# A change to a kernel

A Trainium2 kernel in Tile for eight cores. Each change is traced through the code before it is run; then its result is given, and at the end why.

## The inputs

From the reference program:

~~~python
D_MODEL = 1024
BATCH = 1
SEQ = 512
DEPTH = 2
GRID_W = 64
CTX_LEN = 256
MLA_HEADS = 8
MLA_Q_RANK = 256
MLA_KV_RANK = 128
MLA_NOPE = 64
MLA_ROPE = 32
MLA_V = 64
MLA_QK = MLA_NOPE + MLA_ROPE
MLA_W = MLA_HEADS * MLA_V
SWA_HEADS = 8
SWA_KV_HEADS = 2
SWA_DIM = 64
SWA_W = SWA_HEADS * SWA_DIM
WINDOW = 128
DIFF_HEADS = 4
DIFF_DIM = 64
DIFF_W = DIFF_HEADS * 2 * DIFF_DIM
D_FF = 4 * D_MODEL
N_MOD = 6
Q_BLOCK = 128
ROPE_BASE = 10000.0
EPS = 1e-6
NEG_INF = -1e30
MLA_SCALE = MLA_QK ** -0.5
SWA_SCALE = SWA_DIM ** -0.5
DIFF_SCALE = DIFF_DIM ** -0.5
IN_SPLITS = (MLA_Q_RANK, MLA_KV_RANK, MLA_ROPE,
             SWA_HEADS * SWA_DIM, SWA_KV_HEADS * SWA_DIM, SWA_KV_HEADS * SWA_DIM,
             DIFF_W, DIFF_W, DIFF_W,
             D_MODEL, D_MODEL, D_MODEL)
IN_COLS = sum(IN_SPLITS)
kernel_name = "hybrid_dit_mla_swa_diff_prefix"
~~~

The reference program's inputs, by name, type and shape, before any split over the cores:

~~~text
x: bfloat16 [1, 512, 1024]
c: bfloat16 [1, 1024]
ctx: bfloat16 [1, 256, 1024]
c_ctx: bfloat16 [1024]
w_mod: bfloat16 [2, 1024, 6144]
b_mod: bfloat16 [2, 6144]
g_norm_attn: bfloat16 [2, 1024]
g_norm_mlp: bfloat16 [2, 1024]
w_in: bfloat16 [2, 1024, 5792]
g_q_lora: bfloat16 [2, 256]
w_uq: bfloat16 [2, 256, 768]
g_kv_lora: bfloat16 [2, 128]
w_ukv: bfloat16 [2, 128, 1024]
g_mla_q: bfloat16 [2, 96]
g_mla_k: bfloat16 [2, 96]
w_up_mla: bfloat16 [2, 512, 1024]
g_swa_q: bfloat16 [2, 64]
g_swa_k: bfloat16 [2, 64]
swa_sink: bfloat16 [2, 8]
w_up_swa: bfloat16 [2, 512, 1024]
g_diff_q: bfloat16 [2, 64]
g_diff_k: bfloat16 [2, 64]
lambda_q1: bfloat16 [2, 64]
lambda_k1: bfloat16 [2, 64]
lambda_q2: bfloat16 [2, 64]
lambda_k2: bfloat16 [2, 64]
g_diff_sub: bfloat16 [2, 128]
w_up_diff: bfloat16 [2, 512, 1024]
w_o: bfloat16 [2, 1024, 1024]
w_mlp_in: bfloat16 [2, 1024, 4096]
w_mlp_out: bfloat16 [2, 4096, 1024]
~~~

## The kernel

This version passes the check below. Parts that the changes do not touch are left out, as marked.

~~~python
import math
import ml_dtypes
import numpy as np
import concourse.bass as bass
from concourse import mybir
from concourse.replica_groups import get_cc_xor_peer_info
BF = mybir.dt.bfloat16
FH = mybir.dt.float16
F32 = mybir.dt.float32
I32 = mybir.dt.int32
AF = mybir.ActivationFunctionType
ALU = mybir.AluOpType
AX = mybir.AxisListType
AXES = ("core_a", "core_b", "hbm")
GRP = [list(range(8))]
EPS = 1e-6
P = 128
CH = ((0, 1), (2, 4), (3, 5))
SLOT = {0: 0, 1: 1, 2: 2, 4: 3, 3: 4, 5: 5}
def input_shard_spec():
    g = ("core_a", "core_b")
    return {
# ... lines 23 to 36 left out
def _rope_np():
    pos = np.arange(512)
    row, col = (pos // 64).astype(np.float64), (pos % 64).astype(np.float64)
    def tab(rot):
        half = rot // 2
        f = 10000.0 ** (-np.arange(0, half, 2) / half)
        n = len(f)
        ar, ac = row[:, None] * f, col[:, None] * f
        C = np.concatenate([np.cos(ar), np.cos(ar), np.cos(ac), np.cos(ac)], 1)
        S = np.concatenate([-np.sin(ar), np.sin(ar), -np.sin(ac), np.sin(ac)], 1)
        return C, S
# ... lines 48 to 51 left out
def _mask_np():
    out = np.zeros((2, 128, 768), np.float32)
    for half in range(2):
        q = half * 256 + np.arange(256)
        k = half * 128 + np.arange(384)
        m = np.where(np.abs(q[:, None] - k[None, :]) > 128, np.float32(-1e30), np.float32(0))
        m = m.reshape(2, 128, 3, 128)
        if half:
            m = m[:, :, [1, 2, 0]]
        out[half] = m.reshape(2, 128, 384).transpose(1, 0, 2).reshape(128, 768)
    return out
def kernel(tc, ins, outs):
    from contextlib import ExitStack
    with ExitStack() as st:
        K(tc, ins, outs, st).run()
class K:
    def __init__(self, tc, ins, outs, st):
        self.tc, self.nc, self.ins, self.out = tc, tc.nc, ins, outs[0]
        self.w = st.enter_context(tc.sbuf_pool(name="w", bufs=1))
        self.sb = st.enter_context(tc.sbuf_pool(name="sb", bufs=2))
        self.ps = st.enter_context(tc.psum_pool(name="ps", bufs=2))
        self.uid = 0
    def T(self, shape, dt, tag, bufs=None, pool=None):
        self.uid += 1
        kw = {} if bufs is None else {"bufs": bufs}
        return (pool or self.sb).tile(shape, dt, name=f"{tag}_{self.uid}", tag=tag, **kw)
    def E(self, shape, dt):
        return self.T(shape, dt, "E", bufs=10)
    def C(self, shape, dt, name):
        return self.w.tile(shape, dt, name=name, tag=name)
    def PS(self, shape=(P, 512), dt=F32):
        self.uid += 1
        return self.ps.tile(list(shape), dt, name=f"ps_{self.uid}", tag="mm", bufs=2)
    def PS2(self):
        self.uid += 1
        return self.ps.tile([P, 1024], F32, name=f"pb_{self.uid}", tag="S", bufs=3)
    def after(self, dma, inst):
        self.tc.add_manual_dep(dma.ins, inst.ins.name,
                               mybir.DependencyInfo(mybir.DependencyClass.Sync, mybir.DependencyReason.DATA),
                               reason="load order")
    def load(self, out, in_, eng=None):
        d = (eng or self.nc.sync).dma_start(out, in_)
        if self.gate is not None:
            self.after(d, self.gate)
        return d
    def rsqrt(self, ss, n, scale, tag):
        nc = self.nc
        v = self.T([P, n], F32, "rsv" + tag)
        nc.vector.tensor_scalar(v[:], ss, scale, EPS, ALU.mult, ALU.add)
        return self.rsqrt0(v, n, tag)
    def rsqrt0(self, v, n, tag):
        nc = self.nc
        y = self.T([P, n], F32, "rsy" + tag)
        t = self.T([P, n], F32, "rst" + tag)
        v = v[:, 0:n]
        nc.vector.tensor_scalar(y[:].bitcast(I32), v.bitcast(I32), -0.5, float(0x5F3759DF), ALU.mult, ALU.add)
        for _ in range(2):
            nc.vector.tensor_tensor(t[:], y[:], y[:], ALU.mult)
            nc.vector.scalar_tensor_tensor(t[:], t[:], -0.5, v, ALU.mult, ALU.mult)
            nc.vector.scalar_tensor_tensor(y[:], t[:], 1.5, y[:], ALU.add, ALU.mult)
        return y
    def ag(self, out_ap, in_ap, pattern, stream, kind="repeat"):
        with self.tc.collective(replica_groups=GRP, shared_outs=[out_ap], sems=1, stream=stream) as cc:
            inc = cc.remote_dma_broadcast_einops(out_ap, in_ap, remote_sem=cc.sems[0], **{kind: pattern})
            cc.wait_inc(cc.sems[0], inc, acquire=[out_ap])
            return cc.triggers[-1]
    def run(self):
        nc, tc, ins = self.nc, self.tc, self.ins
        self.pid = pid = nc.partition_id()
        self.half = pid % 2
# ... lines 122 to 124 left out
        self.idb = self.C([P, P], BF, "idb")
        self.idh = self.C([P, P], FH, "idh")
        self.idf = self.C([P, P], F32, "idf")
# ... lines 128 to 132 left out
        self.ones = self.C([P, 1], BF, "ones")
# ... lines 134 to 147 left out
        self.wm, self.win, self.lora = [{}, {}], {}, {}
        self.wu, self.wo, self.w1, self.w2, self.tb = {}, {}, {}, {}, {}
# ... lines 150 to 154 left out
        s2 = self.C([P, 2, 8], F32, "cs2")
# ... lines 156 to 166 left out
        self.xT = self.C([P, 768], F32, "xT")
# ... lines 168 to 172 left out
        vp = self.PS((P, 1024), BF)
        nc.tensor.transpose(vp[:, 0:16], vec[:], self.idb[0:16, 0:16])
        self.vecT = self.C([P, 16], F32, "vecT")
        nc.vector.tensor_copy(self.vecT[:], vp[:, 0:16])
        rs0 = self.norm_rs(st0)
        m0 = self.mod_part(0, (1, 0))
        A1 = self.scale_col(m0[1], self.vecT[:, 12:13], "A1")
        H = [self.norm_send(c * 256, 256, A1, m0[0], True, f"h{c}", self.spread(rs0, 2 * c, 2, True)) for c in range(3)]
        g1 = self.g_stats
        self.load_wk(0, first=True)
        self.load_gains()
        self.gate = g1
        self.rope = self.C([P, 2, 192], F32, "rope")
        self.load(self.rope[:], rope_d[:, bass.ds(self.half * 2, 2), :], nc.scalar)
        self.load_wk(0, first=False)
        self.load_lora(0)
        self.persist()
        self.layer0(H)
    def load_mod(self, l, js):
        for j in js:
            t = self.T([P, 8, 128], BF, "wm", bufs=3, pool=self.w)
            src = self.ins["w_mod"][l].rearrange("(p k) c -> p k c", k=8)
            self.load(t[:], src[:, :, bass.ds(self.pid * 128 + j * 1024, 128)])
            self.wm[l][j] = t
    def wsrc(self, l):
        return self.ins["w_in"][l].rearrange("(k p) c -> p k c", p=P)
    def load_wk(self, l, first=None):
        g, kvh, src = self.g, self.kvh, self.wsrc(l)
        if first is not False:
            self.win[l, "k"] = self.T([P, 8, 544], BF, "wk", bufs=1, pool=self.w)
            self.load(self.win[l, "k"][:, :, 0:128], src[:, :, 256:384])
        if first:
            return
        W = self.win[l, "k"]
        for d, n, s in ((128, 64, bass.ds(kvh * 64 + 928, 64)), (192, 128, bass.ds(g * 128 + 1696, 128)),
                        (320, 32, slice(384, 416)), (352, 64, bass.ds(kvh * 64 + 1056, 64)),
                        (416, 128, bass.ds(g * 128 + 2208, 128))):
            self.load(W[:, :, d:d + n], src[:, :, s])
    def load_wq(self, l):
        g, src = self.g, self.wsrc(l)
        W = self.win[l, "q"] = self.T([P, 8, 512], BF, "wq", bufs=1, pool=self.w)
        for d, n, s in ((0, 256, slice(0, 256)), (256, 128, bass.ds(g * 128 + 416, 128)),
                        (384, 128, bass.ds(g * 128 + 1184, 128))):
            self.load(W[:, :, d:d + n], src[:, :, s])
    def load_wg(self, l):
        src = self.wsrc(l)
        W = self.win[l, "g"] = self.T([P, 8, 384], BF, "wg", bufs=1, pool=self.w)
        for b in range(3):
            self.load(W[:, :, b * 128:(b + 1) * 128], src[:, :, bass.ds(self.pid * 128 + 2720 + b * 1024, 128)])
    def load_lora(self, l):
        ins = self.ins
        uq = self.T([P, 2, 192], BF, "uqb", bufs=1)
        self.load(uq[:], ins["w_uq"][l].rearrange("(k p) c -> p k c", p=P))
        gq = self.T([P, 2], BF, "gqb")
        self.load(gq[:], ins["g_q_lora"][l].rearrange("(k p) -> p k", p=P))
        uk = self.T([P, 256], BF, "ukb", bufs=1)
        self.load(uk[:], ins["w_ukv"][l])
        gk = self.T([P, 1], BF, "gkb")
        self.load(gk[:], ins["g_kv_lora"][l].rearrange("(p o) -> p o", o=1))
        self.lora[l] = (uq, gq, uk, gk)
    def load_gains(self):
        nc, ins = self.nc, self.ins
        self.gain = {}
        for n in ("g_swa_k", "g_diff_k", "g_mla_k", "g_mla_q", "g_swa_q", "g_diff_q",
                  "lambda_q1", "lambda_k1", "lambda_q2", "lambda_k2"):
            d = ins[n].shape[1]
            t = self.C([P, 2, d], BF, "v_" + n)
            self.load(t[:], ins[n].rearrange("l d -> (l d)").partition_broadcast(P).rearrange("p (l d) -> p l d", l=2), nc.scalar)
            self.gain[n] = t
        self.sinkb = self.C([P, 2, 2], BF, "sinkb")
        self.load(self.sinkb[:], ins["swa_sink"].rearrange("l d -> (l d)").partition_broadcast(P).rearrange("p (l d) -> p l d", l=2), nc.scalar)
        self.gsubb = self.C([P, 2], BF, "gsubb")
        self.load(self.gsubb[:], ins["g_diff_sub"].rearrange("l p -> p l"), nc.scalar)
    def load_merge(self, l):
        ins = self.ins
        wu = self.wu[l] = self.T([P, 12, 128], BF, "wu", bufs=1, pool=self.w)
        for b, n in enumerate(("w_up_mla", "w_up_swa", "w_up_diff")):
            self.load(wu[:, b * 4:(b + 1) * 4, :], ins[n][l].rearrange("(k p) c -> p k c", p=P))
        wo = self.wo[l] = self.T([P, 8, 128], BF, "wo", bufs=1, pool=self.w)
        self.load(wo[:], ins["w_o"][l].rearrange("(k p) c -> p k c", p=P))
    def load_mlp(self, l):
        ins = self.ins
        s1 = ins["w_mlp_in"][l].rearrange("(k p) c -> p k c", p=P)
        s2 = ins["w_mlp_out"][l].rearrange("(k p) c -> p k c", p=P)
        self.w1[l], self.w2[l] = [], []
        for i in range(2):
            t = self.E([P, 8, 256], BF)
            self.load(t[:], s1[:, :, i * 256:(i + 1) * 256])
            self.w1[l].append(t)
        for i in range(2):
            t = self.E([P, 2, 1024], BF)
            self.load(t[:], s2[:, i * 2:i * 2 + 2, :])
            self.w2[l].append(t)
    def persist(self):
        nc, C = self.nc, self.C
        self.kv = C([P, 6, 1600], FH, "kv")
        for i in range(3):
            nc.gpsimd.memset(self.kv[:, i, :], 0.0)
        self.qA = C([P, 4, 384], FH, "qA")
        self.qM = C([96, 2, 2, 384], FH, "qM")
    def kA(self, h, rows=P):
        return self.kv[0:rows, :, h * 128:(h + 1) * 128]
    def kB(self, h):
        return self.kv[0:64, :, 960 + h * 128:960 + (h + 1) * 128]
    def kM(self, s, h):
        o = (384 if s == 0 else 1344) + h * 128
        return self.kv[0:96, :, o:o + 128]
    def sv(self, j):
        return self.kv[:, j, 640:704]
    def dv(self, j):
        return self.kv[:, j, 704:832]
    def mv(self, j, h):
        return self.kv[:, j, 832 + h * 64:896 + h * 64]
    def swap(self, l, c):
        w = 1600 if l == 0 else 960
        src, dst = self.kv[:, c, 0:w], self.kv[:, 3 + c, 0:w]
        with self.tc.collective(replica_groups=GRP, shared_outs=[dst], sems=1, stream=f"k{c}") as cc:
            for arm in self.tc.SwitchCoreId([mybir.EngineType.Pool], n=256):
                peer = get_cc_xor_peer_info(arm.logical % 128, 1, node_id_4=arm.node_id_4)
                cc.remote_dma(dst, src, remote_sem=cc.sems[0], pid=peer.peer_pid, routing_id=peer.peer_routing_id,
                              dma_engine_mask=peer.peer_dma_mask)
            cc.wait_inc(cc.sems[0], 16, acquire=[dst])
    def tables(self, l):
# ... lines 296 to 299 left out
        G = self.gain
        tb = self.tb[l] = {"dt": dt}
# ... lines 302 to 316 left out
        gm = self.T([P, 2, 2, 96], F32, "gm", bufs=1)
# ... lines 318 to 328 left out
        mkt = self.T([P, 2, 2, 32], F32, "mkt", bufs=1)
# ... lines 330 to 355 left out
        pr = self.E([P, 2, 64], F32)
# ... lines 357 to 371 left out
        tb.update(gk=gk, gq=gq, gm=gm, kt=kt, qt=qt, mkt=mkt, mqt=mqt, uq=uq, uk=uk, lam=lam, gsub=gsub, sink=sink, nsink=nsink)
    def mod_part(self, l, js):
        nc = self.nc
        ps = self.PS()
        for n, j in enumerate(js):
            for k in range(8):
                nc.tensor.matmul(ps[:, n * 4:n * 4 + 4], lhsT=self.wm[l][j][:, k, :], rhs=self.cT[:, k, :],
                                 start=(k == 0), stop=(k == 7))
        r = {}
        for n, j in enumerate(js):
            t = self.T([P, 2], F32, f"mod{j}")
            nc.vector.tensor_scalar(t[:], ps[:, n * 4:n * 4 + 2], self.vecT[:, l * 6 + j:l * 6 + j + 1], None, ALU.add)
            nc.vector.tensor_tensor(t[:], t[:], ps[:, n * 4 + 2:n * 4 + 4], ALU.add)
            r[j] = t
        return r
    def scale_col(self, sc, gcol, tag):
        t = self.T([P, 2], F32, tag)
        self.nc.vector.tensor_scalar(t[:], sc[:], 1.0, gcol, ALU.add, ALU.mult)
        return t
    def norm_stats(self, t0, n, st):
        nc = self.nc
        nb = n // 128
        sq = self.T([P, n], BF, "msum")
        nc.scalar.activation(sq[:], self.xT[:, t0:t0 + n], AF.Square)
        ps = self.PS()
        for b in range(nb):
            nc.tensor.matmul(ps[:, b:b + 1], lhsT=sq[:, b * 128:(b + 1) * 128], rhs=self.ones[:], start=True, stop=True)
        ssl = self.T([P, nb], F32, f"ssl{nb}")
        nc.vector.tensor_copy(ssl[:], ps[:, 0:nb])
        return self.stats_send(ssl, n, st)
    def stats_send(self, ssl, n, st):
        nb = n // 128
        ssa = self.T([P, 8, nb], F32, f"ssa{nb}")
        self.g_ss = self.ag(ssa[:], ssl[:], "R p f -> S p R f", st)
        return ssa, n
    def norm_rs(self, st):
        nc = self.nc
        ssa, n = st
        nb = n // 128
        ss = self.T([P, nb], F32, f"sst{nb}")
        self.g_stats = nc.vector.tensor_reduce(ss[:], ssa[:].rearrange("p r b -> p b r"), AX.X, ALU.add)
        return self.rsqrt(ss[:], nb, 1.0 / 1024, f"n{nb}")
    def spread(self, rs, b0, nb, big=False):
        pb = self.PS2() if big else self.PS()
        for b in range(nb):
            self.nc.tensor.matmul(pb[:, b * 128:(b + 1) * 128], lhsT=rs[:, b0 + b:b0 + b + 1].to_broadcast([P, 128]), rhs=self.idf[:],
                                  start=True, stop=True)
        return pb
    def norm_recv(self, st):
        return self.spread(self.norm_rs(st), 0, st[1] // 128)
    def norm_send(self, t0, n, A, sh, split, st, pb):
        nc = self.nc
        col = 1 if t0 == 0 else 0
        t = self.T([P, 256], F32, "f256", bufs=3)
        nc.vector.scalar_tensor_tensor(t[:], self.xT[:, t0:t0 + n], A[:, col:col + 1], pb[:, 0:n], ALU.mult, ALU.mult)
        ns = 2 if split else 1
        hh = self.T([P, 2, 256], FH, "hh", bufs=3)
        self.g_act = nc.scalar.activation(hh[:, 0], t[:], AF.Identity, bias=sh[:, col:col + 1])
        if split:
            self.g_send = nc.vector.scalar_tensor_tensor(hh[:, 1], t[:], sh[:, col:col + 1], hh[:, 0], ALU.add, ALU.subtract)
        keep = st[0] == "h"
        eh = [self.T([P, 8, 256], FH, "H", bufs=3) if keep else self.E([P, 8, 256], FH)]
        if split:
            eh.append(self.E([P, 8, 256], FH))
        with self.tc.collective(replica_groups=GRP, shared_outs=[e[:] for e in eh], sems=1, stream=st) as cc:
            inc = 0
            for e, s in zip(eh, range(ns)):
                inc += cc.remote_dma_broadcast_einops(e[:], hh[:, s], remote_sem=cc.sems[0], repeat="R p f -> S p R f")
            cc.wait_inc(cc.sems[0], inc, acquire=[e[:] for e in eh])
            self.g_trig = cc.triggers[-1]
        return eh
    def rope_apply(self, dst, n, Ct, St, h, d, tag, dt):
        nc = self.nc
        b = self.T([P, h, d], dt, "rpb" + tag, bufs=1 if tag == "q" else 2)
        a = self.T([P, h, d], dt, "rpa" + tag, bufs=1 if tag == "q" else 2)
        nv = n.rearrange("p h (a b c) -> p (h a) b c", a=2, b=2)
        bv = b[:].rearrange("p h (a b c) -> p (h a) b c", a=2, b=2)
        sv = St.rearrange("p h (a b c) -> p (h a) b c", a=2, b=2)
        nc.vector.tensor_tensor(bv[:, :, 0, :], nv[:, :, 1, :], sv[:, :, 0, :], ALU.mult)
        nc.vector.tensor_tensor(bv[:, :, 1, :], nv[:, :, 0, :], sv[:, :, 1, :], ALU.mult)
        nc.vector.tensor_tensor(a[:], n, Ct, ALU.mult)
        nc.vector.tensor_tensor(dst, a[:], b[:], ALU.add)
    def own_tokens(self, l, H):
        ns = 2 if l == 0 else 1
        own = self.E([P, 8, ns, 128], FH)
        for s in range(ns):
            self.nc.vector.tensor_copy(own[:, :, s, :], H[s][:, :, bass.ds(self.half * 128, 128)])
        return own
    def kv_tile(self, l, i, own):
        nc = self.nc
        W, tb = self.win[l, "k"], self.tb[l]
        sp = l == 0
        dt = tb["dt"]
        lat = i >= 1
        ns = 2 if sp else 1
        kv = self.kv
        S = self.PS2()
        a, b = S[:, 0:512], S[:, 512:1024]
        for k in range(8):
            for s in range(ns):
                self.g_kv = nc.tensor.matmul(a[:, 0:352], lhsT=own[:, k, s, :], rhs=W[:, k, 0:352],
                                 start=(k == 0 and s == 0), stop=(k == 7 and s == ns - 1))
                if s == 0:
                    nc.tensor.matmul(b[:, 0:192], lhsT=own[:, k, s, :], rhs=W[:, k, 352:544],
                                     start=(k == 0), stop=(k == 7))
        lh = self.T([P, 2, 128], FH, "lh")
        nc.scalar.copy(lh[:, 0], a[:, 0:128])
        v4 = self.T([P, 5], F32, "v4")
        jk = self.T([P, 128], BF, "jk", bufs=1)
        for j, (c0, w, dd) in enumerate(((0, 128, 128), (128, 64, 64), (192, 64, 64), (256, 64, 64), (320, 32, 96))):
            nc.scalar.activation(jk[:, 0:w], a[:, c0:c0 + w], AF.Square, scale=dd ** -0.5, accum_out=v4[:, j:j + 1])
        if sp:
            nc.vector.tensor_tensor(lh[:, 1], a[:, 0:128], lh[:, 0], ALU.subtract)
        nc.scalar.copy(kv[:, i, 640:832], b[:, 0:192])
        nc.vector.tensor_scalar(v4[:], v4[:], EPS, None, ALU.add)
        r4 = self.rsqrt0(v4, 4, "k4")
        pr = self.T([P, 1, 32], F32, "pr")
        pe = a[:, 320:352].unsqueeze(1)
        if lat:
            self.rope_apply(pr[:], pe, tb["mkt"][:, 0, i - 1:i], tb["mkt"][:, 1, i - 1:i], 1, 32, "pe", F32)
        else:
            nc.vector.tensor_tensor(pr[:, 0], a[:, 320:352], tb["gm"][:, 1, 0, 64:96], ALU.mult)
        tp = S[:, 352:480].bitcast(FH)
        for s in range(ns):
            nc.tensor.transpose(tp[:, s * 128:(s + 1) * 128], lh[:, s], self.idh[:])
        lt = self.T([P, 2, 128], FH, "lt")
        nc.scalar.copy(lt[:, 0:ns], tp[:, 0:ns * 128].rearrange("p (s c) -> p s c", s=ns))
        u = S[:, 704:960]
        combos = [(0, 0), (1, 0), (0, 1)] if sp else [(0, 0)]
        for n, (x, y) in enumerate(combos):
            nc.tensor.matmul(u, lhsT=lt[:, x], rhs=tb["uk"][:, y], start=(n == 0), stop=(n == len(combos) - 1))
        s2 = self.T([P, 2], F32, "s2k")
        r96 = self.T([P, 1], F32, "r96")
        nc.vector.tensor_scalar(r96[:], r4[:, 0:1], 96 ** -0.5, None, ALU.mult)
        for h in range(2):
            nc.scalar.activation(jk[:, 0:64], u[:, h * 64:(h + 1) * 64], AF.Square, scale=r96[:], accum_out=s2[:, h:h + 1])
        nc.scalar.activation(kv[:, i, 832:960], u[:, 128:256], AF.Copy, scale=r4[:, 0:1])
        n3 = self.T([P, 3, 64], dt, "n3")
        nc.vector.tensor_tensor(n3[:], a[:, 128:320].rearrange("p (h d) -> p h d", h=3),
                                r4[:, 1:4].unsqueeze(2).to_broadcast([P, 3, 64]), ALU.mult)
        k3 = self.T([P, 3, 3, 64], FH, "k3")
        o3 = self.T([P, 3, 64], F32, "o3", bufs=1)[:] if sp else k3[:, :, 0, :]
        if lat:
            self.rope_apply(o3, n3[:], tb["kt"][:, 0, i - 1], tb["kt"][:, 1, i - 1], 3, 64, "k", dt)
        else:
            nc.vector.tensor_tensor(o3, n3[:], tb["gk"][:, 0], ALU.mult)
        if sp:
            nc.scalar.copy(k3[:, :, 0:2, :], o3.unsqueeze(2).to_broadcast([P, 3, 2, 64]))
            nc.vector.tensor_tensor(k3[:, :, 2, :], o3, k3[:, :, 0, :], ALU.subtract)
        t1 = self.PS((P, 1024), FH)
        for h in range(3):
            if sp:
                nc.tensor.transpose(t1[:, h * 128:(h + 1) * 128], k3[:, h, 0:2, :].rearrange("p a d -> p (a d)"), self.idh[:])
                nc.tensor.transpose(t1[0:64, 384 + h * 128:384 + (h + 1) * 128], k3[:, h, 2, :], self.idh[:])
            else:
                nc.tensor.transpose(t1[0:64, h * 128:(h + 1) * 128], k3[:, h, 0, :], self.idh[:])
        kr = P if sp else 64
        nc.scalar.copy(kv[0:kr, i, 0:384], t1[0:kr, 0:384])
        if sp:
            nc.scalar.copy(kv[0:64, i, 960:1344], t1[0:64, 384:768])
        nc.vector.tensor_scalar(s2[:], s2[:], v4[:, 4:5], None, ALU.add)
        rm = self.rsqrt0(s2, 2, "k2")
        c2 = self.T([P, 2], F32, "c2k")
        nc.vector.tensor_scalar(c2[:], rm[:], r4[:, 0:1], None, ALU.mult)
        mh = self.T([P, 2, 2, 96], FH, "mh", bufs=2)
        mo = self.T([P, 2, 96], F32, "mo", bufs=2)[:] if sp else mh[:, 0]
        nc.vector.tensor_tensor(mo[:, :, 64:96], pr[:].to_broadcast([P, 2, 32]), rm[:].unsqueeze(2).to_broadcast([P, 2, 32]), ALU.mult)
        nc.vector.tensor_tensor(mo[:, :, 0:64], u[:, 0:128].rearrange("p (h d) -> p h d", h=2),
                                c2[:].unsqueeze(2).to_broadcast([P, 2, 64]), ALU.mult)
# ... lines 541 to 543 left out
        t2 = self.PS((P, 1024), FH)
        for s in range(ns):
            for h in range(2):
                nc.tensor.transpose(t2[0:96, (s * 2 + h) * 128:(s * 2 + h + 1) * 128], mh[:, s, h, :], self.idh[:])
        nc.vector.tensor_copy(kv[0:96, i, 384:640], t2[0:96, 0:256])
        if sp:
            nc.vector.tensor_copy(kv[0:96, i, 1344:1600], t2[0:96, 256:512])
        self.swap(l, i)
    def q_tile(self, l, qi, own):
        nc = self.nc
        W, tb = self.win[l, "q"], self.tb[l]
        sp = l == 0
        dt = tb["dt"]
        lat = qi >= 1
        ns = 2 if sp else 1
        ts = slice(qi * 128, (qi + 1) * 128)
        S = self.PS2()
        a = S[:, 0:512]
        for k in range(8):
            for s in range(ns):
                nc.tensor.matmul(a, lhsT=own[:, k, s, :], rhs=W[:, k, :],
                                 start=(k == 0 and s == 0), stop=(k == 7 and s == ns - 1))
        lh = self.T([P, 2, 256], FH, "qlh", bufs=1)
        nc.scalar.copy(lh[:, 0], a[:, 0:256])
        v5 = self.T([P, 5], F32, "v5")
        jk = self.T([P, 256], BF, "jq", bufs=1)
        for j, (c0, w) in enumerate(((0, 256), (256, 64), (320, 64), (384, 64), (448, 64))):
            nc.scalar.activation(jk[:, 0:w], a[:, c0:c0 + w], AF.Square, scale=w ** -0.5, accum_out=v5[:, j:j + 1])
        if sp:
            nc.vector.tensor_tensor(lh[:, 1], a[:, 0:256], lh[:, 0], ALU.subtract)
        nc.vector.tensor_scalar(v5[:], v5[:], EPS, None, ALU.add)
        r5 = self.rsqrt0(v5, 5, "q5")
        tp = S[:, 704:960].bitcast(FH)
        for s in range(ns):
            for k in range(2):
                nc.tensor.transpose(tp[:, (s * 2 + k) * 128:(s * 2 + k + 1) * 128], lh[:, s, k * 128:(k + 1) * 128], self.idh[:])
        lt = self.T([P, 4, 128], FH, "qlt", bufs=1)
        nc.scalar.copy(lt[:, 0:2 * ns], tp[:, 0:256 * ns].rearrange("p (s c) -> p s c", c=128))
        u = S[:, 512:704]
        combos = [(0, 0), (1, 0), (0, 1)] if sp else [(0, 0)]
# ... lines 584 to 588 left out
        s2 = self.T([P, 2], F32, "s2q")
# ... lines 590 to 612 left out
        rm = self.rsqrt(s2[:], 2, 1.0 / 96, "q2")
# ... lines 614 to 619 left out
            nc.vector.tensor_tensor(mo[:, :, 0:64], mq[:, :, 0:64], tb["gm"][:, 0, 0, 0:64].unsqueeze(1).to_broadcast([P, 2, 64]), ALU.mult)
# ... lines 621 to 623 left out
            nc.vector.tensor_tensor(mo, mq[:], tb["gm"][:, 0, 0, :].unsqueeze(1).to_broadcast([P, 2, 96]), ALU.mult)
# ... lines 625 to 632 left out
    def window(self, l):
        nc = self.nc
        kr = P if l == 0 else 64
        self.kwA = self.T([P, 3, 128], FH, "kwA", bufs=1)
        self.kwB = self.T([64, 3, 128], FH, "kwB", bufs=1)
        self.vw = self.T([P, 3, 64], FH, "vw", bufs=1)
        far = bass.ds(self.half + 4, 1)
        for dst, r, c0, c1 in ((self.kwA, kr, 0, 128), (self.kwB, 64, 960, 1088), (self.vw, P, 640, 704)):
            if dst is self.kwB and l == 1:
                continue
            nc.vector.tensor_copy(dst[0:r, 0:2], self.kv[0:r, 1:3, c0:c1])
            nc.vector.tensor_copy(dst[0:r, 2:3], self.kv[0:r, far, c0:c1])
    def attention(self, l, c):
        nc = self.nc
        tb = self.tb[l]
        lat, sp = c > 0, l == 0
        qs = slice(c * 128, (c + 1) * 128)
        y = self.T([P, 3, 128], FH, "y")
        for bi, kind in enumerate("msd"):
# ... lines 652 to 655 left out
            for h in range(2):
                S = self.PS2()
# ... lines 658 to 715 left out
                for j in range(nj):
                    slot = j if lat and kind != "s" else 3 * j
                    if kind == "m":
                        V = self.mv(slot, h)
                    elif kind == "d":
                        V = self.dv(slot)
                    else:
                        V = self.sv(slot) if j < 2 else self.vw[:, j - 2, :]
# ... lines 724 to 741 left out
        nc.vector.tensor_copy(ysend[:, 0:2], ty[:, 0:256].rearrange("p (b f) -> p b f", b=2))
        nc.scalar.activation(ysend[:, 2], ty[:, 256:384], AF.Copy, scale=tb["gsub"][:])
        ey = self.T([P, 8, 3, 128], FH, "ey", bufs=2)
        self.ag(ey[:].rearrange("p r b f -> p r (b f)"), ysend[:].rearrange("p b f -> p (b f)"), "R p f -> S p R f", f"y{c}")
        return ey
    def residual(self, c, ps, gcol):
        col = 1 if c == 0 else 0
        x = self.xT[:, c * 256:(c + 1) * 256]
        self.nc.vector.scalar_tensor_tensor(x, ps[:, 0:256], gcol[:, col:col + 1], x, ALU.mult, ALU.add)
    def chain(self, l, c, H, m, nxt):
        nc = self.nc
        t0, n = c * 256, 256
        S = self.PS2()
        for b in range(3):
            for k in range(8):
                nc.tensor.matmul(S[:, b * n:(b + 1) * n], lhsT=self.win[l, "g"][:, k, b * 128:(b + 1) * 128],
                                 rhs=H[0][:, k, :], start=(k == 0), stop=(k == 7))
        gt = self.T([P, 3, n], FH, "gt", bufs=2)
        nc.scalar.activation(gt[:], S[:, 0:768].rearrange("p (b f) -> p b f", b=3), AF.Tanh, scale=0.5)
        yield
        ey = self.ey[l, c]
        S = self.PS2()
# ... lines 764 to 772 left out
        em = self.E([P, 8, n], FH)
        self.ag(em[:], mm[:], "R p f -> S p R f", f"m{c}")
        yield
        ps = self.PS()
        for k in range(8):
            nc.tensor.matmul(ps[:, 0:n], lhsT=self.wo[l][:, k, :], rhs=em[:, k, :], start=(k == 0), stop=(k == 7))
        self.residual(c, ps, m["g1h"])
        st = self.norm_stats(t0, n, f"s{c}")
        yield
        eh = self.norm_send(t0, n, m["A2"], m[3], False, f"x{c}", self.norm_recv(st))
        yield
        S = self.PS2()
        for q in range(4):
            for k in range(8):
                nc.tensor.matmul(S[:, q * n:(q + 1) * n], lhsT=self.w1[l][q // 2][:, k, (q % 2) * 128:(q % 2 + 1) * 128],
                                 rhs=eh[0][:, k, :], start=(k == 0), stop=(k == 7))
        hid = self.T([P, 4, n], BF, "hid", bufs=1)
        Sv = S[:].rearrange("p (q f) -> p q f", q=4)
        r = self.E([P, 4, n], F32)
# ... lines 792 to 794 left out
        for s4 in range(2):
            S = self.PS2()
# ... lines 797 to 806 left out
        ep = self.E([P, 8, n], BF)
        self.ag(ep[:], pt[:], "R p S f -> S p R f", f"p{c}", kind="rearrange")
        yield
        ps = self.PS()
        for s in range(8):
            nc.tensor.matmul(ps[:, 0:n], lhsT=self.idb[:], rhs=ep[:, s, :], start=(s == 0), stop=(s == 7))
        self.residual(c, ps, m[5])
        if nxt is None:
            self.finish(c)
            return
        st = self.norm_stats(t0, n, f"s{c}")
        yield
        self.H1[c] = self.norm_send(t0, n, nxt["A1"], nxt[0], False, f"h{c}", self.norm_recv(st))
    def mods(self, l):
        m = self.mod_part(l, (2, 4, 3, 5))
        m["g1h"] = self.T([P, 2], F32, "g1h")
        self.nc.vector.tensor_scalar(m["g1h"][:], m[2][:], 0.5, None, ALU.mult)
        m["A2"] = self.scale_col(m[4], self.vecT[:, 14 + l:15 + l], "A2")
        return m
    def layer0(self, H):
        self.ey, self.H1 = {}, {}
        with self.tc.issue_after(self.g_act.ins), self.tc.issue_after(self.g_send.ins):
            self.tables(0)
        own = [self.own_tokens(0, h) for h in H]
        for c in range(3):
# ... lines 832 to 844 left out
            if c > 0:
                self.q_tile(0, c - 1, own[c - 1])
        self.q_tile(0, 2, own[2])
        self.load_wk(1)
        self.load_lora(1)
        self.load_wq(1)
        m = self.mods(0)
        self.load_mod(1, (1, 0, 2))
        self.ey[0, 0] = self.attention(0, 0)
        self.window(0)
        m1 = self.mod_part(1, (1, 0))
        m1["A1"] = self.scale_col(m1[1], self.vecT[:, 13:14], "A1")
        self.load_mod(1, (4, 3, 5))
        ch = [self.chain(0, c, H[c], m, m1) for c in range(3)]
        go = lambda *cs: [next(ch[c], None) for c in cs]
        go(0)
        self.ey[0, 1] = self.attention(0, 1)
        self.tables(1)
        go(0, 1)
        self.ey[0, 2] = self.attention(0, 2)
        go(0, 1, 0, 2)
        self.load_wg(1)
        go(1, 0, 2, 1)
        go(0, 2, 1)
        self.load_merge(1)
        go(0, 2, 1)
        m1.update(self.mods(1))
        self.kv_tile(1, 0, self.own_tokens(1, self.H1[0]))
        go(2, 1)
        self.load_mlp(1)
        own = self.own_tokens(1, self.H1[1])
        self.kv_tile(1, 1, own)
        self.q_tile(1, 1, own)
        go(2, 2)
        own = self.own_tokens(1, self.H1[2])
        self.kv_tile(1, 2, own)
        self.q_tile(1, 2, own)
        self.window(1)
        ch = [None] + [self.chain(1, c, self.H1[c], m1, None) for c in (1, 2)]
        self.ey[1, 1] = self.attention(1, 1)
        go(1)
        self.ey[1, 2] = self.attention(1, 2)
        go(1, 2)
        go(1, 2, 1, 2, 1, 2, 1, 2, 1, 2)
    def finish(self, c):
        nc = self.nc
        xo = self.T([P, 256], BF, "msum")
        nc.scalar.copy(xo[:], self.xT[:, c * 256:(c + 1) * 256])
        tp = self.PS((P, 1024), BF)
        for i in range(2):
            nc.tensor.transpose(tp[:, i * 128:(i + 1) * 128], xo[:, i * 128:(i + 1) * 128], self.idb[:])
        xs = self.T([P, 256], BF, "msum")
        nc.vector.tensor_copy(xs[:], tp[:, 0:256])
        eo = self.E([P, 8, 256], BF)
        self.ag(eo[:], xs[:], "R p f -> S p R f", f"o{c}")
        for i in range(2):
            eng = nc.sync if i % 2 == 0 else nc.scalar
            blk = CH[c][i] - 2
            eng.dma_start(self.out[0][blk * 128:(blk + 1) * 128, :].rearrange("p (r c) -> p r c", r=8), eo[:, :, i * 128:(i + 1) * 128])
~~~

## The check

Each version is built for the chip and then run in the instruction-level simulator with its race detector on. The run must end, and the outputs must be finite and agree with the reference within bounds. A version can fail by a data race, a semaphore race, a deadlock, NaN or inf, wrong values, a read of memory that it has not written, or a refusal by the build. The simulator fills memory that was never written with NaN and refuses most reads of bytes that still belong to an earlier tile. Tile gives a tile its slot at its first write; tiles of one tag take their slots in the order in which the code first writes them, while other ready work may be reordered; a deadlock over slots is found when the kernel is built.

## Change 1, to the kernel above

~~~diff
--- before.py
+++ after.py
@@ -14,6 +14,7 @@
 AXES = ("core_a", "core_b", "hbm")
 GRP = [list(range(8))]
 EPS = 1e-6
+ZW = 260
 P = 128
 CH = ((0, 1), (2, 4), (3, 5))
 SLOT = {0: 0, 1: 1, 2: 2, 4: 3, 3: 4, 5: 5}
@@ -178,6 +179,7 @@
         m0 = self.mod_part(0, (1, 0))
         A1 = self.scale_col(m0[1], self.vecT[:, 12:13], "A1")
         H = [self.norm_send(c * 256, 256, A1, m0[0], True, f"h{c}", self.spread(rs0, 2 * c, 2, True)) for c in range(3)]
+        self.prescale(rs0)
         g1 = self.g_stats
         self.load_wk(0, first=True)
         self.load_gains()
@@ -440,6 +442,101 @@
             cc.wait_inc(cc.sems[0], inc, acquire=[e[:] for e in eh])
             self.g_trig = cc.triggers[-1]
         return eh
+    def prescale(self, rs0):
+        nc = self.nc
+        rb = self.T([P, 6], BF, "rb", bufs=1)
+        nc.gpsimd.tensor_scalar(rb[:], rs0[:], 1.0, None, ALU.min)
+        self.rpc = self.C([P, 6], F32, "rpc")
+        nc.gpsimd.tensor_copy(self.rpc[:], rb[:])
+        self.irp = self.C([P, 6], F32, "irp")
+        nc.vector.reciprocal(self.irp[:], self.rpc[:])
+        self.rpsel = self.C([P, 6, 2], F32, "rpsel")
+        nc.gpsimd.memset(self.rpsel[:], 0.0)
+        nc.gpsimd.tensor_copy(self.rpsel[:, 0:2, 1], self.rpc[:, 0:2])
+        nc.gpsimd.tensor_copy(self.rpsel[:, 2:6, 0], self.rpc[:, 2:6])
+        ps = self.PS2()
+        for b in range(6):
+            nc.tensor.matmul(ps[:, b * 128:(b + 1) * 128], lhsT=rb[:, b:b + 1].to_broadcast([P, 128]), rhs=self.idb[:],
+                             start=True, stop=True)
+        self.rp = self.C([P, 768], BF, "rp")
+        nc.scalar.copy(self.rp[:], ps[:, 0:768])
+    def z_send(self, c, A, st):
+        nc = self.nc
+        col = 1 if c == 0 else 0
+        x = self.xT[:, c * 256:(c + 1) * 256]
+        sq = self.T([P, 256], BF, "msum")
+        nc.scalar.activation(sq[:], x, AF.Square)
+        ps = self.PS()
+        for b in range(2):
+            nc.tensor.matmul(ps[:, b:b + 1], lhsT=sq[:, b * 128:(b + 1) * 128], rhs=self.ones[:], start=True, stop=True)
+        zz = self.T([P, ZW], FH, "hh", bufs=3)
+        nc.vector.scalar_tensor_tensor(zz[:, 0:256], x, A[:, col:col + 1], self.rp[:, c * 256:(c + 1) * 256], ALU.mult, ALU.mult)
+        nc.scalar.copy(zz[:, 256:ZW].bitcast(F32), ps[:, 0:2])
+        eh = self.T([P, 8, ZW], FH, "H", bufs=3) if st[0] == "h" else self.E([P, 8, ZW], FH)
+        self.ag(eh[:], zz[:], "R p f -> S p R f", st)
+        return eh
+    def z_stats(self, c, eh, square):
+        nc = self.nc
+        ss = self.T([P, 2], F32, "sst2")
+        nc.vector.tensor_reduce(ss[:], eh[:, :, 256:ZW].bitcast(F32).rearrange("p r b -> p b r"), AX.X, ALU.add)
+        v = self.T([P, 2], F32, "rsvn2")
+        nc.vector.tensor_scalar(v[:], ss[:], 1.0 / 1024, EPS, ALU.mult, ALU.add)
+        y = self.rsqrt0(v, 2, "n2")
+        rm = self.T([P, 2], F32, "zrm")
+        nc.vector.tensor_tensor(rm[:], v[:], y[:], ALU.mult)
+        rm2 = self.T([P, 2, 2], F32, "zrm2")
+        nc.vector.tensor_tensor(rm2[:], rm[:].unsqueeze(2).to_broadcast([P, 2, 2]), self.rpsel[:, 2 * c:2 * c + 2, :], ALU.mult)
+        ps = self.PS()
+        for b in range(2):
+            nc.tensor.matmul(ps[0:2, b * 128:(b + 1) * 128], lhsT=rm2[:, b, :], rhs=self.idf[:], start=True, stop=True)
+        row = self.T([2, 256], FH, "zrow", bufs=2)
+        nc.scalar.copy(row[:], ps[0:2, 0:256])
+        fe = self.T([P, 2, 2], F32, "zfe", bufs=3)
+        nc.vector.tensor_tensor(fe[:, :, 0], y[:], self.irp[:, 2 * c:2 * c + 2], ALU.mult)
+        nc.vector.tensor_tensor(rm[:], rm[:], self.rpc[:, 2 * c:2 * c + 2], ALU.mult)
+        nc.vector.scalar_tensor_tensor(fe[:, :, 1], rm[:], EPS, rm[:], ALU.mult, ALU.mult)
+        fs = None
+        if square is not None:
+            f = fe[:, :, 0]
+            if square:
+                f2 = self.T([P, 2], F32, "zf2")
+                nc.vector.tensor_tensor(f2[:], f, f, ALU.mult)
+                f = f2[:]
+            for b in range(2):
+                nc.tensor.matmul(ps[:, 256 + b * 128:384 + b * 128], lhsT=f[:, b:b + 1].to_broadcast([P, 128]), rhs=self.idf[:],
+                                 start=True, stop=True)
+            fs = self.T([P, 256], F32, "f256", bufs=3)
+            nc.scalar.copy(fs[:], ps[:, 256:512])
+        return fe, row, fs
+    def shift_send(self, sh, st):
+        s = self.T([P, 2], FH, "shs")
+        self.nc.gpsimd.tensor_copy(s[:], sh[:])
+        es = self.T([P, 8, 2], FH, "she")
+        self.ag(es[:], s[:], "R p f -> S p R f", st)
+        return es
+    def shift_rows(self, es, parts, name):
+        nc = self.nc
+        n = sum(w for w, _ in parts)
+        rows = self.T([2, n], FH, name, bufs=1)
+        o = 0
+        for w, Wk in parts:
+            ps = self.PS()
+            for k in range(8):
+                nc.tensor.matmul(ps[0:2, 0:w], lhsT=es[:, k, :], rhs=Wk(k), start=(k == 0), stop=(k == 7))
+            nc.scalar.copy(rows[:, o:o + w], ps[0:2, 0:w])
+            o += w
+        return rows
+    def mlp_rows(self, l, es):
+        self.b1 = self.shift_rows(es, [(256, lambda k, i=i: self.w1[l][i][:, k, :]) for i in range(2)], "b1")
+    def own_z(self, c):
+        nc = self.nc
+        fe, row, _ = st = self.z_stats(c, self.H1[c], False if c else None)
+        own = self.own_tokens(1, [self.H1[c]])
+        ro = self.T([2, 128], FH, "zro")
+        nc.vector.tensor_copy(ro[:], row[:, bass.ds(self.half * 128, 128)])
+        fo = self.T([P, 1, 2], F32, "zfo")
+        nc.vector.tensor_copy(fo[:], fe[:, bass.ds(self.half, 1), :])
+        return own, ro, fo, st
     def rope_apply(self, dst, n, Ct, St, h, d, tag, dt):
         nc = self.nc
         b = self.T([P, h, d], dt, "rpb" + tag, bufs=1 if tag == "q" else 2)
@@ -457,7 +554,7 @@
         for s in range(ns):
             self.nc.vector.tensor_copy(own[:, :, s, :], H[s][:, :, bass.ds(self.half * 128, 128)])
         return own
-    def kv_tile(self, l, i, own):
+    def kv_tile(self, l, i, own, ro=None, fo=None):
         nc = self.nc
         W, tb = self.win[l, "k"], self.tb[l]
         sp = l == 0
@@ -470,27 +567,38 @@
         for k in range(8):
             for s in range(ns):
                 self.g_kv = nc.tensor.matmul(a[:, 0:352], lhsT=own[:, k, s, :], rhs=W[:, k, 0:352],
-                                 start=(k == 0 and s == 0), stop=(k == 7 and s == ns - 1))
+                                 start=(k == 0 and s == 0), stop=(sp and k == 7 and s == ns - 1))
                 if s == 0:
                     nc.tensor.matmul(b[:, 0:192], lhsT=own[:, k, s, :], rhs=W[:, k, 352:544],
-                                     start=(k == 0), stop=(k == 7))
+                                     start=(k == 0), stop=(sp and k == 7))
+        if not sp:
+            nc.tensor.matmul(a[:, 0:352], lhsT=ro[:], rhs=self.bk[:, 0:352], start=False, stop=True)
+            nc.tensor.matmul(b[:, 0:192], lhsT=ro[:], rhs=self.bk[:, 352:544], start=False, stop=True)
+        pe = a[:, 320:352]
+        if not sp:
+            pet = self.T([P, 32], F32, "pet")
+            nc.scalar.activation(pet[:], pe, AF.Copy, scale=fo[:, 0, 0:1])
+            pe = pet[:]
         lh = self.T([P, 2, 128], FH, "lh")
         nc.scalar.copy(lh[:, 0], a[:, 0:128])
         v4 = self.T([P, 5], F32, "v4")
         jk = self.T([P, 128], BF, "jk", bufs=1)
         for j, (c0, w, dd) in enumerate(((0, 128, 128), (128, 64, 64), (192, 64, 64), (256, 64, 64), (320, 32, 96))):
-            nc.scalar.activation(jk[:, 0:w], a[:, c0:c0 + w], AF.Square, scale=dd ** -0.5, accum_out=v4[:, j:j + 1])
+            nc.scalar.activation(jk[:, 0:w], pe if j == 4 else a[:, c0:c0 + w], AF.Square, scale=dd ** -0.5, accum_out=v4[:, j:j + 1])
         if sp:
             nc.vector.tensor_tensor(lh[:, 1], a[:, 0:128], lh[:, 0], ALU.subtract)
-        nc.scalar.copy(kv[:, i, 640:832], b[:, 0:192])
-        nc.vector.tensor_scalar(v4[:], v4[:], EPS, None, ALU.add)
+        if sp:
+            nc.scalar.copy(kv[:, i, 640:832], b[:, 0:192])
+            nc.vector.tensor_scalar(v4[:], v4[:], EPS, None, ALU.add)
+        else:
+            nc.scalar.activation(kv[:, i, 640:832], b[:, 0:192], AF.Copy, scale=fo[:, 0, 0:1])
+            nc.vector.tensor_scalar(v4[:, 0:4], v4[:, 0:4], fo[:, 0, 1:2], None, ALU.add)
         r4 = self.rsqrt0(v4, 4, "k4")
         pr = self.T([P, 1, 32], F32, "pr")
-        pe = a[:, 320:352].unsqueeze(1)
         if lat:
-            self.rope_apply(pr[:], pe, tb["mkt"][:, 0, i - 1:i], tb["mkt"][:, 1, i - 1:i], 1, 32, "pe", F32)
+            self.rope_apply(pr[:], pe.unsqueeze(1), tb["mkt"][:, 0, i - 1:i], tb["mkt"][:, 1, i - 1:i], 1, 32, "pe", F32)
         else:
-            nc.vector.tensor_tensor(pr[:, 0], a[:, 320:352], tb["gm"][:, 1, 0, 64:96], ALU.mult)
+            nc.vector.tensor_tensor(pr[:, 0], pe, tb["gm"][:, 1, 0, 64:96], ALU.mult)
         tp = S[:, 352:480].bitcast(FH)
         for s in range(ns):
             nc.tensor.transpose(tp[:, s * 128:(s + 1) * 128], lh[:, s], self.idh[:])
@@ -506,10 +614,10 @@
         for h in range(2):
             nc.scalar.activation(jk[:, 0:64], u[:, h * 64:(h + 1) * 64], AF.Square, scale=r96[:], accum_out=s2[:, h:h + 1])
         nc.scalar.activation(kv[:, i, 832:960], u[:, 128:256], AF.Copy, scale=r4[:, 0:1])
-        n3 = self.T([P, 3, 64], dt, "n3")
+        n3 = self.T([P, 3, 64], dt, "n3", bufs=1)
         nc.vector.tensor_tensor(n3[:], a[:, 128:320].rearrange("p (h d) -> p h d", h=3),
                                 r4[:, 1:4].unsqueeze(2).to_broadcast([P, 3, 64]), ALU.mult)
-        k3 = self.T([P, 3, 3, 64], FH, "k3")
+        k3 = self.T([P, 3, 3, 64], FH, "k3", bufs=1)
         o3 = self.T([P, 3, 64], F32, "o3", bufs=1)[:] if sp else k3[:, :, 0, :]
         if lat:
             self.rope_apply(o3, n3[:], tb["kt"][:, 0, i - 1], tb["kt"][:, 1, i - 1], 3, 64, "k", dt)
@@ -529,7 +637,7 @@
         nc.scalar.copy(kv[0:kr, i, 0:384], t1[0:kr, 0:384])
         if sp:
             nc.scalar.copy(kv[0:64, i, 960:1344], t1[0:64, 384:768])
-        nc.vector.tensor_scalar(s2[:], s2[:], v4[:, 4:5], None, ALU.add)
+        nc.vector.tensor_scalar(s2[:], s2[:], v4[:, 4:5], 0.0 if sp else EPS, ALU.add, ALU.add)
         rm = self.rsqrt0(s2, 2, "k2")
         c2 = self.T([P, 2], F32, "c2k")
         nc.vector.tensor_scalar(c2[:], rm[:], r4[:, 0:1], None, ALU.mult)
@@ -549,7 +657,7 @@
         if sp:
             nc.vector.tensor_copy(kv[0:96, i, 1344:1600], t2[0:96, 256:512])
         self.swap(l, i)
-    def q_tile(self, l, qi, own):
+    def q_tile(self, l, qi, own, ro=None, fo=None):
         nc = self.nc
         W, tb = self.win[l, "q"], self.tb[l]
         sp = l == 0
@@ -562,7 +670,9 @@
         for k in range(8):
             for s in range(ns):
                 nc.tensor.matmul(a, lhsT=own[:, k, s, :], rhs=W[:, k, :],
-                                 start=(k == 0 and s == 0), stop=(k == 7 and s == ns - 1))
+                                 start=(k == 0 and s == 0), stop=(sp and k == 7 and s == ns - 1))
+        if not sp:
+            nc.tensor.matmul(a, lhsT=ro[:], rhs=self.bq[:], start=False, stop=True)
         lh = self.T([P, 2, 256], FH, "qlh", bufs=1)
         nc.scalar.copy(lh[:, 0], a[:, 0:256])
         v5 = self.T([P, 5], F32, "v5")
@@ -571,7 +681,7 @@
             nc.scalar.activation(jk[:, 0:w], a[:, c0:c0 + w], AF.Square, scale=w ** -0.5, accum_out=v5[:, j:j + 1])
         if sp:
             nc.vector.tensor_tensor(lh[:, 1], a[:, 0:256], lh[:, 0], ALU.subtract)
-        nc.vector.tensor_scalar(v5[:], v5[:], EPS, None, ALU.add)
+        nc.vector.tensor_scalar(v5[:], v5[:], EPS if sp else fo[:, 0, 1:2], None, ALU.add)
         r5 = self.rsqrt0(v5, 5, "q5")
         tp = S[:, 704:960].bitcast(FH)
         for s in range(ns):
@@ -744,10 +854,15 @@
         ey = self.T([P, 8, 3, 128], FH, "ey", bufs=2)
         self.ag(ey[:].rearrange("p r b f -> p r (b f)"), ysend[:].rearrange("p b f -> p (b f)"), "R p f -> S p R f", f"y{c}")
         return ey
-    def residual(self, c, ps, gcol):
+    def residual(self, c, ps, gcol, f2=None):
         col = 1 if c == 0 else 0
         x = self.xT[:, c * 256:(c + 1) * 256]
-        self.nc.vector.scalar_tensor_tensor(x, ps[:, 0:256], gcol[:, col:col + 1], x, ALU.mult, ALU.add)
+        if f2 is None:
+            self.nc.vector.scalar_tensor_tensor(x, ps[:, 0:256], gcol[:, col:col + 1], x, ALU.mult, ALU.add)
+        else:
+            t = f2
+            self.nc.vector.scalar_tensor_tensor(t[:], ps[:, 0:256], gcol[:, col:col + 1], f2[:], ALU.mult, ALU.mult)
+            self.nc.vector.tensor_tensor(x, x, t[:], ALU.add)
     def chain(self, l, c, H, m, nxt):
         nc = self.nc
         t0, n = c * 256, 256
@@ -755,9 +870,16 @@
         for b in range(3):
             for k in range(8):
                 nc.tensor.matmul(S[:, b * n:(b + 1) * n], lhsT=self.win[l, "g"][:, k, b * 128:(b + 1) * 128],
-                                 rhs=H[0][:, k, :], start=(k == 0), stop=(k == 7))
+                                 rhs=H[0][:, k, 0:n], start=(k == 0), stop=(l == 0 and k == 7))
+            if l == 1:
+                nc.tensor.matmul(S[:, b * n:(b + 1) * n], lhsT=self.bg[:, b * 128:(b + 1) * 128], rhs=H[1][1][:], start=False, stop=True)
         gt = self.T([P, 3, n], FH, "gt", bufs=2)
-        nc.scalar.activation(gt[:], S[:, 0:768].rearrange("p (b f) -> p b f", b=3), AF.Tanh, scale=0.5)
+        gv = S[:, 0:768].rearrange("p (b f) -> p b f", b=3)
+        if l == 1:
+            gs = self.E([P, 3, n], F32)
+            nc.vector.tensor_tensor(gs[:], gv, H[1][2][:].unsqueeze(1).to_broadcast([P, 3, n]), ALU.mult)
+            gv = gs[:]
+        nc.scalar.activation(gt[:], gv, AF.Tanh, scale=0.5)
         yield
         ey = self.ey[l, c]
         S = self.PS2()
@@ -777,15 +899,16 @@
         for k in range(8):
             nc.tensor.matmul(ps[:, 0:n], lhsT=self.wo[l][:, k, :], rhs=em[:, k, :], start=(k == 0), stop=(k == 7))
         self.residual(c, ps, m["g1h"])
-        st = self.norm_stats(t0, n, f"s{c}")
-        yield
-        eh = self.norm_send(t0, n, m["A2"], m[3], False, f"x{c}", self.norm_recv(st))
+        eh = self.z_send(c, m["A2"], f"x{c}")
         yield
         S = self.PS2()
         for q in range(4):
             for k in range(8):
                 nc.tensor.matmul(S[:, q * n:(q + 1) * n], lhsT=self.w1[l][q // 2][:, k, (q % 2) * 128:(q % 2 + 1) * 128],
-                                 rhs=eh[0][:, k, :], start=(k == 0), stop=(k == 7))
+                                 rhs=eh[:, k, 0:n], start=(k == 0), stop=False)
+        _, row, f2 = self.z_stats(c, eh, True)
+        for q in range(4):
+            nc.tensor.matmul(S[:, q * n:(q + 1) * n], lhsT=self.b1[:, q * 128:(q + 1) * 128], rhs=row[:], start=False, stop=True)
         hid = self.T([P, 4, n], BF, "hid", bufs=1)
         Sv = S[:].rearrange("p (q f) -> p q f", q=4)
         r = self.E([P, 4, n], F32)
@@ -810,15 +933,15 @@
         ps = self.PS()
         for s in range(8):
             nc.tensor.matmul(ps[:, 0:n], lhsT=self.idb[:], rhs=ep[:, s, :], start=(s == 0), stop=(s == 7))
-        self.residual(c, ps, m[5])
+        self.residual(c, ps, m[5], f2)
         if nxt is None:
             self.finish(c)
             return
-        st = self.norm_stats(t0, n, f"s{c}")
-        yield
-        self.H1[c] = self.norm_send(t0, n, nxt["A1"], nxt[0], False, f"h{c}", self.norm_recv(st))
+        self.H1[c] = self.z_send(c, nxt["A1"], f"h{c}")
     def mods(self, l):
-        m = self.mod_part(l, (2, 4, 3, 5))
+        m = self.mod_part(l, (2, 4, 3, 5) if l == 0 else (4, 3, 5))
+        if l == 1:
+            m[2] = self.m2
         m["g1h"] = self.T([P, 2], F32, "g1h")
         self.nc.vector.tensor_scalar(m["g1h"][:], m[2][:], 0.5, None, ALU.mult)
         m["A2"] = self.scale_col(m[4], self.vecT[:, 14 + l:15 + l], "A2")
@@ -849,12 +972,16 @@
         self.load_lora(1)
         self.load_wq(1)
         m = self.mods(0)
+        es = self.shift_send(m[3], "sh0")
         self.load_mod(1, (1, 0, 2))
         self.ey[0, 0] = self.attention(0, 0)
         self.window(0)
-        m1 = self.mod_part(1, (1, 0))
+        m1 = self.mod_part(1, (1, 0, 2))
+        self.m2 = m1[2]
         m1["A1"] = self.scale_col(m1[1], self.vecT[:, 13:14], "A1")
+        es1 = self.shift_send(m1[0], "sh1")
         self.load_mod(1, (4, 3, 5))
+        self.mlp_rows(0, es)
         ch = [self.chain(0, c, H[c], m, m1) for c in range(3)]
         go = lambda *cs: [next(ch[c], None) for c in cs]
         go(0)
@@ -862,30 +989,37 @@
         self.tables(1)
         go(0, 1)
         self.ey[0, 2] = self.attention(0, 2)
-        go(0, 1, 0, 2)
+        go(0, 1, 2)
         self.load_wg(1)
-        go(1, 0, 2, 1)
-        go(0, 2, 1)
+        W = self.win[1, "k"]
+        self.bk = self.shift_rows(es1, [(352, lambda k: W[:, k, 0:352]), (192, lambda k: W[:, k, 352:544])], "bk")
+        go(2, 0, 1)
+        Wq = self.win[1, "q"]
+        self.bq = self.shift_rows(es1, [(512, lambda k: Wq[:, k, :])], "bq")
+        go(2, 1)
         self.load_merge(1)
+        Wg = self.win[1, "g"]
+        self.bg = self.shift_rows(es1, [(384, lambda k: Wg[:, k, :])], "bg")
         go(0, 2, 1)
         m1.update(self.mods(1))
-        self.kv_tile(1, 0, self.own_tokens(1, self.H1[0]))
-        go(2, 1)
+        es = self.shift_send(m1[3], "sh0")
         self.load_mlp(1)
-        own = self.own_tokens(1, self.H1[1])
-        self.kv_tile(1, 1, own)
-        self.q_tile(1, 1, own)
-        go(2, 2)
-        own = self.own_tokens(1, self.H1[2])
-        self.kv_tile(1, 2, own)
-        self.q_tile(1, 2, own)
+        own, ro, fo, _ = self.own_z(0)
+        self.kv_tile(1, 0, own, ro, fo)
+        go(2)
+        z = [None] * 3
+        for c in (1, 2):
+            own, ro, fo, z[c] = self.own_z(c)
+            self.kv_tile(1, c, own, ro, fo)
+            self.q_tile(1, c, own, ro, fo)
         self.window(1)
-        ch = [None] + [self.chain(1, c, self.H1[c], m1, None) for c in (1, 2)]
+        self.mlp_rows(1, es)
+        ch = [None] + [self.chain(1, c, (self.H1[c], z[c]), m1, None) for c in (1, 2)]
         self.ey[1, 1] = self.attention(1, 1)
         go(1)
         self.ey[1, 2] = self.attention(1, 2)
         go(1, 2)
-        go(1, 2, 1, 2, 1, 2, 1, 2, 1, 2)
+        go(1, 2, 1, 2, 1, 2)
     def finish(self, c):
         nc = self.nc
         xo = self.T([P, 256], BF, "msum")
~~~

### Trace

**Step 1. The hunks in order.**
- `ZW = 260`: 256 fp16 columns plus 4 that hold two fp32 sums.
- `run`: `prescale(rs0)` after the three layer-0 sends.
- New helpers `prescale`, `z_send`, `z_stats`, `shift_send`, `shift_rows`, `mlp_rows`, `own_z`. They use, among others, tags rb, hh, H, E, zrm, zrm2, zrow, zfe, zf2, f256, shs, she, zro, zfo, PSUM tags mm and S, and constants rpc, irp, rpsel, rp.
- `kv_tile`, `q_tile`: a K=2 matmul closes each layer-1 group; `pet`, `fo` factors; n3 and k3 drop to one buffer.
- `residual`: optional factor `f2`.
- `chain`: rank-2 term in gate and MLP, `z_send` in place of stats plus send, two yields removed.
- `mods`, `layer0`: layer-1 mod 2 moves earlier; shift gathers; new `go` counts.

**Step 2. `prescale`.** `rs0` is `[P,6]`. `rb`, `rpc`, `irp` and `rp` are written before any read. The GpSimd operands are all SBUF, so the rule that GpSimd cannot touch PSUM is kept. `rpsel` is zeroed, then column 1 gets blocks 0:2 and column 0 gets blocks 2:6. That matches `col = 1 if c == 0 else 0`. The matmuls fill 768 fp32 columns in 128-wide pieces, none crossing a bank of 512. Closed.

**Step 3. `z_send` layout.** Is the bitcast aligned? `zz[:, 256:ZW]` starts at byte 512 and holds 8 bytes, two fp32. In the gathered tile each rank's row is 520 bytes, and the sums sit at 520r+512, a multiple of 4. The tile is 8·260·2 = 4160 bytes against 4096 before, so E and H slots grow by 64 bytes each. The whole SBUF total cannot be formed from the printed lines.

**Step 4. `z_stats`.** `ps[0:2, 0:256]` is written by two one-matmul groups, then `ps[:, 256:512]` by two more. Later starts clear bits, not data, and nothing accumulates here. The row copy and the factor copy read complete values. `fs` uses `f256` with three buffers: the layer-0 values for c=0,1,2 are consumed by `residual`, then `own_z(1)` and `own_z(2)` take slots. No cycle shows.

**Step 5. `kv_tile`, `q_tile`.** `a` is `S[:, 0:512]`, `b` is `S[:, 512:1024]`: separate banks. Each gets one start at k=0. The closing matmul, `lhsT=ro[:]` of `[2,128]` against `bk` `[2,352]`, adds with start=False while the bits of its columns are still set. The `tp` and `u` uses of those banks come after these groups. In `q_tile` the bank of `a` has one group. These accumulate correctly.

**Step 6. Gate in `chain`.** For b=0: eight matmuls, then the `bg` matmul, and only then b=1 starts in columns 256:512 of the same bank. Each group is finished before the next start clears the bits. Sound.

**Step 7. MLP in `chain`.** Does the same order hold here? No. The loop runs all four q first:
`start=(k == 0), stop=False`, and only afterwards `lhsT=self.b1[...], rhs=row[:], start=False, stop=True`.
With n=256, q=0 occupies columns 0:256 and q=1 columns 256:512 of one bank; q=2 and q=3 share the next.
- q=0, k=0..7: the sum stands in columns 0:256, bits set.
- q=1, k=0: start clears the bits of the whole 2 KiB bank across the written quadrants, as the Trainium skill's PSUM page states, including columns 0:256.
- q=1, k=1..7 set only columns 256:512.
- The `b1` matmul for q=0 has start=False onto clear bits, so it overwrites the sum with the rank-2 term alone.

The q=2 sum is lost the same way when q=3 starts; q=1 and q=3 add correctly. On a chip half of the hidden columns are therefore wrong in both layers, finite and without an error. The old code had complete groups before each next start, so the clear did no harm there.

**Step 8. Shift rows.** `shift_rows` for bk, bq and bg reads weights loaded by `load_wk(1)`, `load_wq(1)` and `load_wg(1)` before it. `load_wg(1)` follows each layer-0 chain's first step. `mlp_rows(0, es)` needs `w1[0]`; its load is in left-out lines of `layer0`, so it is not judged. Tag `she` has two buffers for three tiles; the first tile's reader, `mlp_rows(0)`, precedes the third. Mod weights: (1,0,2) is three tiles, all read by one `mod_part` before (4,3,5) loads. This closes.

**Step 9. Generator counts, layer 0.** Old layer-0 nexts for c=0: 1+1+2+1+1+1 = 7, matching six printed yields plus the end. That also excludes a hidden yield, since `H1[0]` is needed right after the seventh. The new chain yields after gate, after `em`, after `z_send`, after `ep`: four, so the fifth next ends it.
- c=0: `go(0)`, `go(0, 1)`, `go(0, 1, 2)`, `go(2, 0, 1)`, `go(0, 2, 1)` = 5.
- c=1: `go(0, 1)`, `go(0, 1, 2)`, `go(2, 0, 1)`, `go(2, 1)`, `go(0, 2, 1)` = 5.
- c=2: `go(0, 1, 2)`, `go(2, 0, 1)`, `go(2, 1)`, `go(0, 2, 1)`, `go(2)` = 5.

All of `H1` is set before its `own_z`.

**Step 10. Generator counts, layer 1.** The old path to `finish` had five yields, so six nexts: c=2 had 1 from `go(1, 2)` plus 5. The new path has four yields, so five nexts. c=1: `go(1)`, `go(1, 2)` and three from `go(1, 2, 1, 2, 1, 2)` = 5, and `finish(1)` runs. c=2: one from `go(1, 2)` plus three = 4. It stops at the yield after the `ep` gather.

So the last `residual(2, ...)`, the one after the `ep` gather, and `finish(2)` are never traced. `CH[2]` is (3, 5), so output blocks 1 and 3, rows 128:256 and 384:512, get no `dma_start`. Only `finish` is printed writing `self.out`, and `finish(1)` covers blocks 0 and 2. Layer 1 removed one yield from this path but two pairs from the list. Nothing waits on the missing work, so it causes no hang.

**Step 11. Weighing.** Two faults are certain on every schedule. Step 10 leaves half the output rows unwritten; such memory holds NaN in the simulator, so the finiteness test meets it before any comparison. On a chip Step 7 gives finite but wrong numbers in the remaining rows. No build refusal, race or cycle was found in the printed lines. The forecast is non-finite output, with wrong values as the alternative should the output buffer begin finite.

Verdict before the run: it produces NaN or inf (chance of passing: 2 in 100).

### Result

The version produced NaN or inf.

~~~text
concourse.bass_interp.WorkerFailure: Worker process crashed during simulation: 1 (exit code 1), 2 (exit code 1), 3 (exit code 1), 4 (exit code 1), 5 (exit code 1), 6 (exit code 1), 7 (exit code 1), 8 (exit code 1)
Worker 1 raised bass_rust.NonfiniteError: hh_413_2724 has 9 nan elements, 0.027043269230769232%
(The other workers' errors are in this exception's `raised`, and on stderr.)
~~~

## Trying a fix

Nine of the tile's elements are 0.02704 per cent of it, so it has 33280 elements, 128 by `ZW = 260`: the fp16 `zz` of `z_send`, tag hh. Its last four columns hold two fp32 sums through `.bitcast(F32)`. Each sum's low half is arbitrary mantissa; as fp16 it has exponent 31 about once in 32 times, some 8 of 256. The collective sends the tile as fp16. Step 3 checked only alignment. The sums can travel as true fp16 numbers without losing fp32's use: the mean of squares as a rounded part and its remainder fills the same four columns. Scaling by 1/128 guards against overflow. Two further faults mended: step 7's MLP groups, each now closed before the next start, and step 10's missing `next` for c=2.

~~~diff
--- before.py
+++ after.py
@@ -472,5 +472,6 @@
         zz = self.T([P, ZW], FH, "hh", bufs=3)
         nc.vector.scalar_tensor_tensor(zz[:, 0:256], x, A[:, col:col + 1], self.rp[:, c * 256:(c + 1) * 256], ALU.mult, ALU.mult)
-        nc.scalar.copy(zz[:, 256:ZW].bitcast(F32), ps[:, 0:2])
+        nc.scalar.activation(zz[:, 256:258], ps[:, 0:2], AF.Copy, scale=1.0 / 128)
+        nc.vector.scalar_tensor_tensor(zz[:, 258:ZW], ps[:, 0:2], 1.0 / 128, zz[:, 256:258], ALU.mult, ALU.subtract)
         eh = self.T([P, 8, ZW], FH, "H", bufs=3) if st[0] == "h" else self.E([P, 8, ZW], FH)
         self.ag(eh[:], zz[:], "R p f -> S p R f", st)
@@ -478,8 +479,9 @@
     def z_stats(self, c, eh, square):
         nc = self.nc
-        ss = self.T([P, 2], F32, "sst2")
-        nc.vector.tensor_reduce(ss[:], eh[:, :, 256:ZW].bitcast(F32).rearrange("p r b -> p b r"), AX.X, ALU.add)
+        ss = self.T([P, 4], F32, "sst2")
+        nc.vector.tensor_reduce(ss[:], eh[:, :, 256:ZW].rearrange("p r b -> p b r"), AX.X, ALU.add)
         v = self.T([P, 2], F32, "rsvn2")
-        nc.vector.tensor_scalar(v[:], ss[:], 1.0 / 1024, EPS, ALU.mult, ALU.add)
+        nc.vector.tensor_tensor(v[:], ss[:, 0:2], ss[:, 2:4], ALU.add)
+        nc.vector.tensor_scalar(v[:], v[:], 1.0 / 8, EPS, ALU.mult, ALU.add)
         y = self.rsqrt0(v, 2, "n2")
         rm = self.T([P, 2], F32, "zrm")
@@ -902,4 +904,5 @@
         eh = self.z_send(c, m["A2"], f"x{c}")
         yield
+        _, row, f2 = self.z_stats(c, eh, True)
         S = self.PS2()
         for q in range(4):
@@ -907,6 +910,4 @@
                 nc.tensor.matmul(S[:, q * n:(q + 1) * n], lhsT=self.w1[l][q // 2][:, k, (q % 2) * 128:(q % 2 + 1) * 128],
                                  rhs=eh[:, k, 0:n], start=(k == 0), stop=False)
-        _, row, f2 = self.z_stats(c, eh, True)
-        for q in range(4):
             nc.tensor.matmul(S[:, q * n:(q + 1) * n], lhsT=self.b1[:, q * 128:(q + 1) * 128], rhs=row[:], start=False, stop=True)
         hid = self.T([P, 4, n], BF, "hid", bufs=1)
@@ -1020,5 +1021,5 @@
         self.ey[1, 2] = self.attention(1, 2)
         go(1, 2)
-        go(1, 2, 1, 2, 1, 2)
+        go(1, 2, 1, 2, 1, 2, 2)
     def finish(self, c):
         nc = self.nc
~~~

Every element sent is now a finite fp16 number; rounded part plus remainder keep about 22 bits, and 1/128 times 1/8 restores 1/1024. Each MLP group ends before its bank's next start, and the fifth `next` of c=2 reaches `finish(2)`. The four-column `ss` stays within a 32-byte slot. What weighs against it is a value fault that the early stop hid, chiefly in layer 1 and in left-out lines. Chance of passing: 72 in 100.

The patched version passed the check.

The run confirms the set of four edits together; it tested none alone and was not on a chip. The patch cures: every sent element is a true fp16 number, and the MLP groups and `finish(2)` are mended. It gives up the fp32 width of the sums, and adds two vector instructions for each tile that `z_send` sends and `z_stats` reads. In the code all MLP matmuls now come after `z_stats`.

## Why change 1 failed

The simulator tests the operand of a send like the one in `z_send` for NaN in the dtype under which it is sent, whatever the bytes mean to their reader. Before the change `ssl` and `ssa` were fp32 tiles in a gather of their own, and `hh` held fp16 numbers only. In the failing code matmuls and `own_tokens` read only columns below 256, and `z_stats` bitcasts the rest back.

On a chip a copy in one dtype moves the same bits, so for the reported failure only the checker objects.

The trace in hindsight. The outcome was reached by a wrong cause. Step 3 came to the deciding line but asked only "Is the bitcast aligned?", and not what the sums' halves are as fp16. Step 11 is false: "the finiteness test meets it before any comparison" blames unwritten output rows, while the message names a tile that, in the code, only the send in `z_send` reads.

Steps 7 and 10 stand on recount, and the patched version has neither fault: each `b1` matmul now closes its group before the next start in the bank, and `go(1, 2, 1, 2, 1, 2, 2)` gives both chains five nexts. Neither fault was shown alone (not run). Step 8 left the load of `w1[0]` open on left-out lines.

To carry over. When a change packs values of one dtype into a tile of another floating-point dtype through a bitcast, such as fp32 sums into fp16, check the dtype under which every later send or read takes those bytes, because the simulator tests for NaN in that dtype.
